# # Tail of the final RMS norm: the last token tile's normalisation split between the vector and scalar engines

A Trainium2 kernel in raw Bass, reviewed for correctness before it was run.

## The reference

~~~python
import math, functools
import jax, jax.numpy as jnp
from jax import lax
import numpy as np
D_MODEL = 1024
BATCH = 1
SEQ = 512
DEPTH = 2
CHUNK = 64
N_MIXERS = 4
HEAD_DIM = 64
ROT_DIM = HEAD_DIM // 4
ROPE_THETA = 500000.0
NORM_EPS = 1e-6
QBLK = 128
NEG_INF = -1e30
A_HEADS = D_MODEL // HEAD_DIM
A_KV_HEADS = 4
WINDOW = 128
WIN_CHUNKS = WINDOW // CHUNK
B_HEADS = D_MODEL // (2 * HEAD_DIM)
C_HEADS = D_MODEL // HEAD_DIM
C_LOOKBACK = 8
MAX_REL = 256
D_HEADS = D_MODEL // HEAD_DIM
D_KV_HEADS = 4
IDX_HEADS = 8
IDX_DIM = 64
TOPK_MAX = 256
D_FF = 2816
CONV_W = 3
A_IN = (A_HEADS + 2 * A_KV_HEADS) * HEAD_DIM
B_IN = 3 * B_HEADS * 2 * HEAD_DIM
C_IN = 3 * C_HEADS * HEAD_DIM
D_IN = (D_HEADS + 2 * D_KV_HEADS) * HEAD_DIM + IDX_HEADS * IDX_DIM + IDX_DIM + IDX_HEADS
kernel_name = 'hybrid_chunk_causal_interleaved_trunk'
def rms_norm(x, gain):
    xf = x.astype(jnp.float32)
    y = xf * lax.rsqrt(jnp.mean(xf * xf, axis=-1, keepdims=True) + NORM_EPS)
    return (y * gain.astype(jnp.float32)).astype(x.dtype)
def rope_tables(positions):
    inv_freq = jnp.power(ROPE_THETA, -jnp.arange(0, ROT_DIM, 2, dtype=jnp.float32) / ROT_DIM)
    ang = positions.astype(jnp.float32)[..., None] * inv_freq
    return jnp.cos(ang)[:, :, None, :], jnp.sin(ang)[:, :, None, :]
def apply_partial_rope(x, cos, sin):
    half = ROT_DIM // 2
    xr = x[..., :ROT_DIM].astype(jnp.float32)
    x1, x2 = xr[..., :half], xr[..., half:]
    rot = jnp.concatenate([x1 * cos - x2 * sin, x2 * cos + x1 * sin], axis=-1)
    return jnp.concatenate([rot.astype(x.dtype), x[..., ROT_DIM:]], axis=-1)
def chunk_band(x, n_chunks):
    nc = x.shape[0] // CHUNK
    xc = x.reshape((nc, CHUNK) + x.shape[1:])
    xp = jnp.pad(xc, [(n_chunks - 1, 0)] + [(0, 0)] * (xc.ndim - 1))
    idx = jnp.arange(nc)[:, None] + jnp.arange(n_chunks)[None, :]
    return xp[idx].reshape((nc, n_chunks * CHUNK) + x.shape[1:])
def band_valid(nc, n_chunks):
    src = jnp.arange(nc)[:, None] - (n_chunks - 1) + jnp.arange(n_chunks)[None, :]
    return jnp.repeat(src >= 0, CHUNK, axis=1)
def to_blocks(x):
    b, s = x.shape[:2]
    return jnp.moveaxis(x.reshape((b, s // QBLK, QBLK) + x.shape[2:]), 1, 0)
def from_blocks(y):
    nb, b, q = y.shape[:3]
    return jnp.moveaxis(y, 0, 1).reshape((b, nb * q) + y.shape[3:])
def sliding_sink_attention(h, w_in, sinks, w_out, cos, sin):
    b, s, _ = h.shape
    nc = s // CHUNK
    g = A_HEADS // A_KV_HEADS
    q, k, v = jnp.split(h @ w_in, [A_HEADS * HEAD_DIM, (A_HEADS + A_KV_HEADS) * HEAD_DIM], axis=-1)
    q = apply_partial_rope(q.reshape(b, s, A_HEADS, HEAD_DIM), cos, sin)
    k = apply_partial_rope(k.reshape(b, s, A_KV_HEADS, HEAD_DIM), cos, sin)
    v = v.reshape(b, s, A_KV_HEADS, HEAD_DIM)
    qc = q.reshape(b, nc, CHUNK, A_KV_HEADS, g, HEAD_DIM)
    band = functools.partial(chunk_band, n_chunks=WIN_CHUNKS)
    kb = jax.vmap(band)(k)
    vb = jax.vmap(band)(v)
    sc = jnp.einsum('bcqhgd,bckhd->bchgqk', qc, kb, preferred_element_type=jnp.float32) * HEAD_DIM ** -0.5
    valid = band_valid(nc, WIN_CHUNKS)[None, :, None, None, None, :]
    sc = jnp.where(valid, sc, NEG_INF)
    sink = jnp.broadcast_to(sinks.astype(jnp.float32).reshape(1, 1, A_KV_HEADS, g, 1, 1), sc.shape[:-1] + (1,))
    p = jax.nn.softmax(jnp.concatenate([sc, sink], axis=-1), axis=-1)[..., :-1]
    o = jnp.einsum('bchgqk,bckhd->bcqhgd', p.astype(v.dtype), vb)
    return o.reshape(b, s, A_HEADS * HEAD_DIM) @ w_out
def differential_attention(h, w_in, lam_q1, lam_k1, lam_q2, lam_k2, subln, w_out, cos, sin, lambda_init):
    b, s, _ = h.shape
    q, k, v = jnp.split(h @ w_in, 3, axis=-1)
    q = apply_partial_rope(q.reshape(b, s, B_HEADS * 2, HEAD_DIM), cos, sin).reshape(b, s, B_HEADS, 2, HEAD_DIM)
    k = apply_partial_rope(k.reshape(b, s, B_HEADS * 2, HEAD_DIM), cos, sin).reshape(b, s, B_HEADS, 2, HEAD_DIM)
    v = v.reshape(b, s, B_HEADS, 2 * HEAD_DIM)
    f32 = jnp.float32
    lam = (jnp.exp(jnp.sum(lam_q1.astype(f32) * lam_k1.astype(f32)))
           - jnp.exp(jnp.sum(lam_q2.astype(f32) * lam_k2.astype(f32))) + lambda_init)
    kchunk = jnp.arange(s) // CHUNK
    scale = HEAD_DIM ** -0.5
    def block(args):
        qb, n = args
        sc = jnp.einsum('bqhmd,bkhmd->bhmqk', qb, k, preferred_element_type=f32) * scale
        qchunk = (n * QBLK + jnp.arange(QBLK)) // CHUNK
        sc = jnp.where(kchunk[None, :] <= qchunk[:, None], sc, NEG_INF)
        p = jax.nn.softmax(sc, axis=-1)
        a = p[:, :, 0] - lam * p[:, :, 1]
        return jnp.einsum('bhqk,bkhe->bqhe', a.astype(v.dtype), v)
    o = from_blocks(lax.map(block, (to_blocks(q), jnp.arange(s // QBLK))))
    o = rms_norm(o, subln) * (1.0 - lambda_init)
    return o.reshape(b, s, B_HEADS * 2 * HEAD_DIM) @ w_out
def chunked_relpos_attention(h, w_in, rel_bias, w_out):
    b, s, _ = h.shape
    nc = s // CHUNK
    nband = C_LOOKBACK + 1
    q, k, v = [t.reshape(b, s, C_HEADS, HEAD_DIM) for t in jnp.split(h @ w_in, 3, axis=-1)]
    qpos = jnp.arange(CHUNK)[:, None]
    kpos = jnp.arange(nband * CHUNK)[None, :]
    rel = jnp.clip(C_LOOKBACK * CHUNK + qpos - kpos, -MAX_REL, MAX_REL) + MAX_REL
    bias = rel_bias.astype(jnp.float32)[:, rel]
    valid = band_valid(nc, nband)[:, None, None, :]
    scale = HEAD_DIM ** -0.5
    def one_sequence(args):
        qs, ks, vs = args
        qc = qs.reshape(nc, CHUNK, C_HEADS, HEAD_DIM)
        kb = chunk_band(ks, nband)
        vb = chunk_band(vs, nband)
        sc = jnp.einsum('cqhd,ckhd->chqk', qc, kb, preferred_element_type=jnp.float32) * scale + bias
        sc = jnp.where(valid, sc, NEG_INF)
        p = jax.nn.softmax(sc, axis=-1)
        o = jnp.einsum('chqk,ckhd->cqhd', p.astype(vs.dtype), vb)
        return o.reshape(s, C_HEADS * HEAD_DIM)
    o = lax.map(one_sequence, (q, k, v))
    return o @ w_out
def dsa_attention(h, w_in, idx_knorm, w_out, cos, sin):
    b, s, _ = h.shape
    g = D_HEADS // D_KV_HEADS
    topk = min(TOPK_MAX, s // 4)
    o1 = D_HEADS * HEAD_DIM
    o2 = o1 + D_KV_HEADS * HEAD_DIM
    o3 = o2 + D_KV_HEADS * HEAD_DIM
    o4 = o3 + IDX_HEADS * IDX_DIM
    o5 = o4 + IDX_DIM
    q, k, v, iq, ik, iw = jnp.split(h @ w_in, [o1, o2, o3, o4, o5], axis=-1)
    q = apply_partial_rope(q.reshape(b, s, D_HEADS, HEAD_DIM), cos, sin).reshape(b, s, D_KV_HEADS, g, HEAD_DIM)
    k = apply_partial_rope(k.reshape(b, s, D_KV_HEADS, HEAD_DIM), cos, sin)
    v = v.reshape(b, s, D_KV_HEADS, HEAD_DIM)
    iq = apply_partial_rope(iq.reshape(b, s, IDX_HEADS, IDX_DIM), cos, sin)
    ik = apply_partial_rope(rms_norm(ik, idx_knorm).reshape(b, s, 1, IDX_DIM), cos, sin)[:, :, 0]
    iw = iw.astype(jnp.float32) * IDX_HEADS ** -0.5
    kchunk = jnp.arange(s) // CHUNK
    gather = jax.vmap(lambda t, i: t[i])
    scale = HEAD_DIM ** -0.5
    def block(args):
        qb, iqb, iwb, n = args
        qchunk = (n * QBLK + jnp.arange(QBLK)) // CHUNK
        logits = jnp.einsum('bqhd,bkd->bqhk', iqb, ik, preferred_element_type=jnp.float32) * IDX_DIM ** -0.5
        score = jnp.einsum('bqh,bqhk->bqk', iwb, jax.nn.relu(logits))
        score = jnp.where(kchunk[None, None, :] <= qchunk[None, :, None], score, NEG_INF)
        _, sel = lax.top_k(score, topk)
        sel_valid = (sel // CHUNK) <= qchunk[None, :, None]
        ks = gather(k, sel)
        vs = gather(v, sel)
        sc = jnp.einsum('bqhgd,bqkhd->bhgqk', qb, ks, preferred_element_type=jnp.float32) * scale
        sc = jnp.where(sel_valid[:, None, None], sc, NEG_INF)
        p = jax.nn.softmax(sc, axis=-1)
        return jnp.einsum('bhgqk,bqkhd->bqhgd', p.astype(vs.dtype), vs)
    o = from_blocks(lax.map(block, (to_blocks(q), to_blocks(iq), to_blocks(iw), jnp.arange(s // QBLK))))
    return o.reshape(b, s, D_HEADS * HEAD_DIM) @ w_out
def conv_ffn(h, w_up, conv_w, conv_b, w_down):
    a, gate = jnp.split(h @ w_up, 2, axis=-1)
    a = lax.conv_general_dilated(a, conv_w[:, None, :], window_strides=(1,), padding=[(CONV_W - 1, 0)],
                                 dimension_numbers=('NWC', 'WIO', 'NWC'), feature_group_count=D_FF) + conv_b
    return (jax.nn.silu(a) * gate) @ w_down
def _n_layers_of(kind):
    return len(range(kind, DEPTH, N_MIXERS))
def setup_inputs(seed: int = 0) -> dict:
    key = jax.random.key(seed)
    ks = iter(jax.random.split(key, 32))
    f32 = jnp.float32
    def w(shape, fan_in):
        return jax.random.normal(next(ks), shape, f32) * fan_in ** -0.5
    def gain(shape):
        return 1.0 + 0.02 * jax.random.normal(next(ks), shape, f32)
    def small(shape, sc):
        return sc * jax.random.normal(next(ks), shape, f32)
    na, nb, nc, nd = (_n_layers_of(i) for i in range(N_MIXERS))
    x = jax.random.normal(next(ks), (BATCH, SEQ, D_MODEL), f32)
    offset = jax.random.randint(next(ks), (BATCH, 1), 0, 4096, dtype=jnp.int32)
    positions = (offset + jnp.arange(SEQ, dtype=jnp.int32)[None, :]).astype(jnp.int32)
    return {
        'x': x,
        'positions': positions,
        'attn_norm': gain((DEPTH, D_MODEL)),
        'ffn_norm': gain((DEPTH, D_MODEL)),
        'ffn_w_up': w((DEPTH, D_MODEL, 2 * D_FF), D_MODEL),
        'ffn_conv_w': w((DEPTH, CONV_W, D_FF), CONV_W),
        'ffn_conv_b': small((DEPTH, D_FF), 0.02),
        'ffn_w_down': w((DEPTH, D_FF, D_MODEL), D_FF),
        'a_w_in': w((na, D_MODEL, A_IN), D_MODEL),
        'a_sinks': small((na, A_HEADS), 0.5),
        'a_w_out': w((na, A_HEADS * HEAD_DIM, D_MODEL), A_HEADS * HEAD_DIM),
        'b_w_in': w((nb, D_MODEL, B_IN), D_MODEL),
        'b_lam_q1': small((nb, HEAD_DIM), 0.1),
        'b_lam_k1': small((nb, HEAD_DIM), 0.1),
        'b_lam_q2': small((nb, HEAD_DIM), 0.1),
        'b_lam_k2': small((nb, HEAD_DIM), 0.1),
        'b_subln': gain((nb, 2 * HEAD_DIM)),
        'b_w_out': w((nb, B_HEADS * 2 * HEAD_DIM, D_MODEL), B_HEADS * 2 * HEAD_DIM),
        'c_w_in': w((nc, D_MODEL, C_IN), D_MODEL),
        'c_rel_bias': small((nc, C_HEADS, 2 * MAX_REL + 1), 0.1),
        'c_w_out': w((nc, C_HEADS * HEAD_DIM, D_MODEL), C_HEADS * HEAD_DIM),
        'd_w_in': w((nd, D_MODEL, D_IN), D_MODEL),
        'd_idx_knorm': gain((nd, IDX_DIM)),
        'd_w_out': w((nd, D_HEADS * HEAD_DIM, D_MODEL), D_HEADS * HEAD_DIM),
        'final_norm': gain((D_MODEL,)),
    }
def reference(x, positions, attn_norm, ffn_norm, ffn_w_up, ffn_conv_w, ffn_conv_b, ffn_w_down,
              a_w_in, a_sinks, a_w_out, b_w_in, b_lam_q1, b_lam_k1, b_lam_q2, b_lam_k2, b_subln, b_w_out,
              c_w_in, c_rel_bias, c_w_out, d_w_in, d_idx_knorm, d_w_out, final_norm):
    cos, sin = rope_tables(positions)
    for i in range(DEPTH):
        j, kind = divmod(i, N_MIXERS)
        h = rms_norm(x, attn_norm[i])
        if kind == 0:
            y = sliding_sink_attention(h, a_w_in[j], a_sinks[j], a_w_out[j], cos, sin)
        elif kind == 1:
            lambda_init = 0.8 - 0.6 * math.exp(-0.3 * i)
            y = differential_attention(h, b_w_in[j], b_lam_q1[j], b_lam_k1[j], b_lam_q2[j], b_lam_k2[j],
                                       b_subln[j], b_w_out[j], cos, sin, lambda_init)
        elif kind == 2:
            y = chunked_relpos_attention(h, c_w_in[j], c_rel_bias[j], c_w_out[j])
        else:
            y = dsa_attention(h, d_w_in[j], d_idx_knorm[j], d_w_out[j], cos, sin)
        x = x + y
        x = x + conv_ffn(rms_norm(x, ffn_norm[i]), ffn_w_up[i], ffn_conv_w[i], ffn_conv_b[i], ffn_w_down[i])
    return rms_norm(x, final_norm)
_drawn_inputs = setup_inputs
def setup_inputs(seed=0):
    import zlib
    import numpy as np
    out = dict(_drawn_inputs(seed))
    spreads = {}
    factors = {'attn_norm': 2.726,
     'ffn_conv_b': 3.625,
     'a_sinks': 64.0,
     'b_lam_q2': 190.151,
     'b_subln': 49.122,
     'final_norm': 23.215}
    for name, (base, spread) in spreads.items():
        noise = np.random.default_rng([zlib.crc32(name.encode()), seed]).standard_normal(out[name].shape)
        drawn = base * np.exp(spread * noise) if base else spread * noise
        out[name] = __import__('jax').numpy.asarray(drawn.astype(out[name].dtype))
    for name, factor in factors.items():
        out[name] = (out[name] * factor).astype(out[name].dtype)
    return out
~~~

## The kernel before

This version passed the check below.

Parts that the change does not touch are left out, as marked.

~~~python
from contextlib import ExitStack
from itertools import chain
import math
import concourse.bass as bass
from concourse import mybir
P = 128
T = 512
NT = T // P
D = 1024
KC = D // P
HD = 64
UW = 384
F = 2816
FB = F // P
CONVW = 3
EPS = 1e-6
NEG = -1e30
SCALE = HD ** -0.5
THETA, ROT = 500000.0, HD // 4
HALF = ROT // 2
LAMBDA_INIT = 0.8 - 0.6 * math.exp(-0.3 * 1)
TWO_PI_PARTS = (6.28125, 0.0019350051879882812, 3.019916050561733e-07)
ROUND = 12582912.0
PI_BELOW = 3.1415925
UA, UB = 4, 8
FIRST_BACK = 3
OB, ODC = 4, 2
PHASES = {}
# ... lines 29 to 38 left out
ORDER = list(PHASES)
PER_UNIT_B = 3 + 4 * 4
R_CONVW, R_CONVB, R_ATTN, R_FFN, R_SUBLN, R_ALL = 0, 66, 88, 96, 104, 105
CONSTS = 1 + HALF + 4 + 10
ALU = mybir.AluOpType
ACT = mybir.ActivationFunctionType
AX = mybir.AxisListType
# ... lines 46 to 49 left out
class Chain:
    def __init__(self, eng, sem):
        self.eng, self.sem, self.base, self.k = eng, sem, 0, 0
    def link(self, ins):
        ins.then_inc(self.sem, 1)
        self.k += 1
        self.eng.wait_ge(self.sem, self.base + self.k)
    def mark(self, ins):
        ins.then_inc(self.sem, 1)
# ... lines 59 to 65 left out
def trunk(nc, x, positions, attn_norm, ffn_norm, ffn_w_up, ffn_conv_w, ffn_conv_b, ffn_w_down,
# ... lines 67 to 69 left out
    with ctx:
        def sb(name, shape, dt=F32, stack=ctx):
            return stack.enter_context(nc.sbuf_tensor(name, shape, dt))
        def sem(name):
            return ctx.enter_context(nc.semaphore(name))
# ... lines 75 to 124 left out
        with ExitStack() as st:
            x_tok = sb("x_tok", [P, NT, D], F32, st)
            grow = sb("grow", [KC, P], F32, st)
            vrow = sb("vrow", [P, 2, P], F32, st)
# ... lines 129 to 139 left out
        ps = ctx.enter_context(nc.psum_tensor("ps", [P, 8, T], F32))
        PJ, TB, OBK = (0, 1), 6, 7
        OUT_BANKS = ((0, 1, TB, 3), (0, 1, 2, 3))
        OUT_AHEAD = (6, 7)
# ... lines 144 to 177 left out
        hlo_done = sem("hlo_done")
        proj_done = sem("proj_done")
        proj_out = sem("proj_out")
        rope_done = sem("rope_done")
        vlo_done = sem("vlo_done")
        vhi2_done = sem("vhi2_done")
        vlo2_done = sem("vlo2_done")
        tr_done = sem("tr_done")
        thi_done = sem("thi_done")
        tlo_done = sem("tlo_done")
        ptr_done = sem("ptr_done")
        phi_done = sem("phi_done")
        plo_done = sem("plo_done")
        s_done = sem("s_done")
        nb_done = sem("nb_done")
        exp_done = sem("exp_done")
        p_done = sem("p_done")
        pv_done = sem("pv_done")
        ohi_done = sem("ohi_done")
        olo_done = sem("olo_done")
        osq_done = sem("osq_done")
        oms_done = sem("oms_done")
        oln_done = sem("oln_done")
        orstd_done = sem("orstd_done")
        otmp_done = sem("otmp_done")
        oproj_done = sem("oproj_done")
        up_done = sem("up_done")
        conv_done = sem("conv_done")
        silu_done = sem("silu_done")
        u_done = sem("u_done")
        uhi_done = sem("uhi_done")
        ulo_done = sem("ulo_done")
        down_used = sem("down_used")
        down_done = sem("down_done")
        y_sq = sem("y_sq")
        y_based = sem("y_based")
        y_ln = sem("y_ln")
        y_root = sem("y_root")
        y_out = sem("y_out")
        gain_end_landed = sem("gain_end_landed")
        gain_landed = sem("gain_landed")
        half_landed = sem("half_landed")
        stored = sem("stored")
        dve_self = sem("dve_self")
        def first_x(kc, t=None):
            if t is None:
                return ps[:, 4 + kc // 2, (kc % 2) * 2 * P:(kc % 2 + 1) * 2 * P]
            return ps[:, 4 + kc // 2, (kc % 2 * 2 + t % 2) * P:(kc % 2 * 2 + t % 2 + 1) * P]
        def pair_cols(pair):
            return slice(pair * 2 * P, (pair + 1) * 2 * P)
        def qk_bank(u, c):
            return (TB, 2, 3)[c] if isinstance(u, int) and u == 0 else TB
        def pj(u, t):
            return t if isinstance(u, int) and u == 0 else PJ[t % 2]
        def values(kind, dst, s, t, bank):
            src = ps[:, bank, 2 * P:UW]
            if kind == "B":
                return dst[:, s, t, :], src
            return (dst[:, s, t, :].rearrange("p (c d) -> p c d", c=2),
                    src[:, HD:].unsqueeze(1).broadcast_to((P, 2, HD)))
        def probs(kind, dst, t):
            if kind == "B":
                n = (t + 1) * P
                return dst[:, t % 2, 0:n], ps[:, s_bank(t), 0:n]
            return dst[:, 0, :], ps[:, s_bank(t), :]
        def outputs_a(dst, u, t, e):
            rows = slice(e * HD, (e + 1) * HD)
            src = ps[:, OBK, :].rearrange("p (j e c q) -> p e c j q", j=2, e=2, c=2)
            return (dst[rows, 2 * u:2 * u + 2, t * P:(t + 1) * P].rearrange("p c (j q) -> p c j q", j=2),
                    src[rows, e, :, :, :])
        def keys_of(tensor, rows, t, j):
            blocks = tensor[rows, 2, :].rearrange("p (b k) -> p b k", b=2 * NT)
            step = NT if j or t == 0 else NT - 1
            return blocks[:, t:t + step + 1:step, :]
        def keys_by_parity(ap):
            return ap.rearrange("p (par t k) -> p t par k", par=2, t=NT)
        def shifted(kept, tensor, u, half):
            rows = slice(half * HD, (half + 1) * HD)
            return (kept[rows, 1, 0:(NT - 1) * P].rearrange("p (t d) -> p t d", t=NT - 1),
# ... lines 257 to 259 left out
        block = ctx.enter_context(nc.Block())
        def first(ph):
            return PHASES[ph][0]
        def n_blocks(ph):
# ... lines 264 to 276 left out
        QFILLS = {"A": 3, "B": 2}
        FILL0 = {"A": 0, "B": UA * 3}
        NORM = {"A": 0, "F0": 1, "B": 2, "F1": 3}
        PHASE = {"A": "attnA", "B": "attnB"}
# ... lines 281 to 284 left out
        def layer(ph):
            return 0 if first(ph) < first("attnB") else 1
        def wait_used(eng, ph, i):
            l = layer(ph)
# ... lines 289 to 294 left out
            elif isinstance(i, int) and i == FB - 1:
                eng.wait_ge(down_done, KC * (l + 1))
            else:
                eng.wait_ge(down_used, i + ((FB - 1) * l + 1))
        @block.sync
        def _(sp):
            xv = x.rearrange("b (t p) d -> p (b t) d", p=P)
            for t in range(2):
                sp.dma_start(x_tok[:, t, :], xv[:, t, :]).then_inc(x_landed[t], 16)
            def load_attn(ph, s, i, chunks, signal):
                w, qw, kvw = (a_w_in, 256, 64) if ph == "attnA" else (b_w_in, P, P)
                wv = w[0].rearrange("(k p) n -> p k n", p=P)
                rv = raw[:, s, :].rearrange("p (k n) -> p k n", k=KC)
                sp.dma_start(rv[:, chunks, 0:qw], wv[:, chunks, bass.ds(i * qw, qw)]).then_inc(signal, 16)
                for side in range(2):
                    at = qw + side * kvw
                    sp.dma_start(rv[:, chunks, at:at + kvw],
                                 wv[:, chunks, bass.ds(i * kvw + (D if side == 0 else v_at(ph)), kvw)])\
                      .then_inc(signal, 16)
            def load(ph, s, turn, wait):
                i = 2 * turn + s
                if wait == "own":
                    sp.wait_ge(lo_done, part_done(ph, i - 2))
                elif wait == "before":
                    q = ORDER[ORDER.index(ph) - 1]
                    sp.wait_ge(lo_done, part_done(q, n_blocks(q) - 2 + s))
                if ph[:4] == "attn":
                    load_attn(ph, s, i, slice(0, KC), raw_landed[s])
                elif ph[:3] == "out":
                    w = a_w_out if ph == "outA" else b_w_out
                    wv = w[0].rearrange("(k p) n -> p k n", p=P)
                    rv = raw[:, s, 0:cols(ph)].rearrange("p (k n) -> p k n", k=KC)
                    sp.dma_start(rv, wv[:, :, bass.ds(i * ODC * P, ODC * P)])\
                      .then_inc(raw_landed[s], 16)
                elif ph[:2] == "up":
                    wv = ffn_w_up[int(ph[2])].rearrange("(k p) n -> p k n", p=P)
                    rv = raw[:, s, 0:cols(ph)].rearrange("p (k g n) -> p k g n", k=KC, g=2)
                    for g in range(2):
                        sp.dma_start(rv[:, :, g, :], wv[:, :, bass.ds(i * P + g * F, P)])\
                          .then_inc(raw_landed[s], 16)
                else:
                    wv = ffn_w_down[int(ph[4])].rearrange("(f p) n -> p f n", p=P)
                    sp.dma_start(raw[:, s, 0:D], wv[:, bass.ds(i, 1), :])\
                      .then_inc(raw_landed[s], 16)
            def v_at(ph):
                return D + 256 if ph == "attnA" else 2 * D
            def vectors(l):
                n = CONVW * FB
                sp.dma_start(vrow[R_CONVW:R_CONVW + n, l, :],
                             ffn_conv_w[l].rearrange("c (f p) -> (c f) p", p=P)).then_inc(vec_landed, 16)
                sp.dma_start(vrow[R_CONVB:R_CONVB + FB, l, :],
                             ffn_conv_b[l].rearrange("(f p) -> f p", p=P)).then_inc(vec_landed, 16)
                sp.dma_start(vrow[R_ATTN:R_ATTN + KC, l, :],
                             attn_norm[l].rearrange("(f p) -> f p", p=P)).then_inc(vec_landed, 16)
                sp.dma_start(vrow[R_FFN:R_FFN + KC, l, :],
                             ffn_norm[l].rearrange("(f p) -> f p", p=P)).then_inc(vec_landed, 16)
            load_attn("attnA", 0, 0, slice(0, KC // 2), half_landed)
            load_attn("attnA", 0, 0, slice(KC // 2, KC), raw_landed[0])
            for t in range(2, NT):
                sp.dma_start(x_tok[:, t, :], xv[:, t, :]).then_inc(x_landed[t], 16)
            load("attnA", 1, 0, None)
            vectors(0)
            vectors(1)
            sp.dma_start(vrow[R_SUBLN:R_SUBLN + 1, 1, :], b_subln).then_inc(vec_landed, 16)
            sp.dma_start(sink_in[:, :], a_sinks.partition_broadcast(P)).then_inc(sink_landed, 16)
            for i, v in enumerate((b_lam_q1, b_lam_k1, b_lam_q2, b_lam_k2)):
                sp.dma_start(lam[:, i, :], v.partition_broadcast(P)).then_inc(lam_landed, 16)
            for ph in ORDER:
                for s in range(2):
                    if ph != ORDER[0]:
                        load(ph, s, 0, "before")
                if ph == "up1":
                    sp.wait_ge(olo_done, NT * UA + UB)
                    sp.dma_start(gain_end.rearrange("p a b -> p (a b)"), final_norm.partition_broadcast(P))\
                      .then_inc(gain_end_landed, 16)
                if n_blocks(ph) == 4:
                    for s in range(2):
                        load(ph, s, 1, "own")
                else:
                    with sp.Fori(1, n_blocks(ph) // 2) as r:
                        for s in range(2):
                            load(ph, s, r, "own")
            ov = out.rearrange("b (t p) d -> p (b t) d", p=P)
            half = D // 2
            for b in range(2 * NT):
                sp.wait_ge(y_out, b + 1)
                at = slice(b % 2 * half, (b % 2 + 1) * half)
                sp.dma_start(ov[:, b // 2, at], x_tok[:, b // 2, at]).then_inc(stored, 16)
            sp.wait_ge(stored, 16 * 2 * NT)
        @block.gpsimd
        def _(pool):
            pool.memset(ident[:, :], 0.0).then_inc(const_done, 1)
            pool.wait_ge(const_done, 1)
            pool.affine_select(out=ident[:, :], in_=ident[:, :], compare_op=ALU.not_equal, fill=1.0,
                               base=0, pattern=[[-1, P]], channel_multiplier=1).then_inc(ident_done, 1)
            for i in range(HALF):
                pool.memset(invf[:, i:i + 1], inv_freq(i)).then_inc(const_done, 1)
            pool.memset(ones_d[:, :], 1.0 / D).then_inc(const_done, 1)
            pool.memset(eps[:, :], EPS).then_inc(const_done, 1)
            pool.memset(mask_q[:, :], 0.0).then_inc(const_done, 1)
            pool.memset(mask_k[:, :], 0.0).then_inc(const_done, 1)
            pool.wait_ge(const_done, 1 + HALF + 4)
            for row in (0, HD):
                pool.memset(mask_q[row:row + 1, 0:HD], 1.0).then_inc(const_done, 1)
                pool.memset(mask_q[row + 32:row + 33, HD:P], 1.0).then_inc(const_done, 1)
                pool.memset(mask_k[row:row + 1, 0:HD], NEG).then_inc(const_done, 1)
                pool.memset(mask_k[row:row + 1, 3 * HD:4 * HD], NEG).then_inc(const_done, 1)
                pool.memset(mask_k[row + 32:row + 33, 0:2 * HD], NEG).then_inc(const_done, 1)
            pool.wait_ge(const_done, CONSTS)
        @block.tensor
        def _(pe):
            def hi_lo(out_, a_hi, a_lo, b_hi, b_lo, start, stop):
                pe.matmul(out_, a_lo, b_hi, start=start, stop=False)
                pe.matmul(out_, a_hi, b_lo, start=False, stop=False)
                return pe.matmul(out_, a_hi, b_hi, start=False, stop=stop)
            pe.wait_ge(ident_done, 1)
            def keep_running(k):
                for _ in range(k):
                    pe.transpose(ps[:, 3, 0:P], ident[:, :], ident[:, :])
            keep_running(12)
            pe.wait_ge(pos_done, 1)
            pe.transpose(ps[:, 0, 0:NT], pos_f[:, :], ident[0:NT, 0:NT]).then_inc(posT_tr, 1)
            pe.wait_ge(gain_landed, 16)
            pe.transpose(ps[:, 1, 0:KC], grow[:, :], ident[0:KC, 0:KC]).then_inc(posT_tr, 1)
            for t in range(2):
                pe.wait_ge(x_landed[t], 16)
                for kc in range(KC):
                    ins = pe.transpose(first_x(kc, t), x_tok[:, t, kc * P:(kc + 1) * P], ident[:, :])
                    if t == 1:
                        ins.then_inc(x_tr0, 1)
# ... lines 425 to 441 left out
            def projection(kind, u, s, tiles):
# ... lines 443 to 452 left out
                for t, kc in order:
                    tok = slice(t * P, (t + 1) * P)
                    if kc == 0 and not first_unit:
                        unit1 = isinstance(u, int) and u == 1 and t < 2
                        pe.wait_ge(vlo_done, tile0 + (t - NT + 1 if unit1 else t - 1))
# ... lines 458 to 759 left out
            def down_pair(l, r, is_first, is_last):
# ... lines 761 to 768 left out
                for s, dc in order:
# ... lines 770 to 781 left out
                    if is_last and s == 1:
                        ins.then_inc(down_done, 1)
                    elif dc == (3 if is_first and s == 0 else KC - 1):
                        ins.then_inc(down_used, 1)
# ... lines 786 to 790 left out
            def down_tok_pair(r, is_first, is_last):
# ... lines 792 to 802 left out
                for s, t in order:
# ... lines 804 to 811 left out
                    for h in range(2):
# ... lines 813 to 815 left out
                        if is_last and s == 1:
                            ins.then_inc(down_done, 1)
                    if not (is_last and s == 1) and (s, t) == [x for x in order if x[0] == s][-1]:
                        ins.then_inc(down_used, 1)
# ... lines 820 to 846 left out
        def _(act):
            def high(ph, s, turn, used=None, c=0, wait=None):
# ... lines 849 to 854 left out
                if c == 0 if wait is None else wait:
                    act.wait_ge(raw_landed[s], landed(ph, s, turn) if isinstance(turn, int)
                                else turn * (16 * PHASES[ph][3]) + landed(ph, s, 0))
                act.activation(w_hi[:, s, at], raw[:, s, at], ACT.Copy).then_inc(hi_done, 1)
            def high_after(ph, b, c=0):
                if b + 2 < n_blocks(ph):
# ... lines 861 to 866 left out
            def gained(norm, dc, gain):
                act.wait_ge(x_ready, KC * norm + dc + 1)
                act.activation(h_hi[:, dc, :], xT[:, dc, :], ACT.Copy, scale=gain).then_inc(hhi_done, 1)
            def square(norm, dc):
                if KC * (norm - 1) + dc >= 2:
                    act.wait_ge(ss_done, KC * (norm - 1) + dc - 1)
                act.activation(sq[:, dc % 2, :], xT[:, dc, :], ACT.Square).then_inc(sq_done, 1)
            def rsqrt(norm, dst, src, scale=1.0):
                if norm != NORM["A"]:
                    act.wait_ge(ms_done, norm)
                act.activation(dst, src, ACT.Ln, bias=eps[:, :], scale=scale).then_inc(ln_done, 1)
                act.wait_ge(ln_done, norm + 1)
                act.activation(dst, dst, ACT.Exp, scale=-0.5).then_inc(rstd_done, 1)
            def take(kind, u, s, t):
                n = u * NT + (NT * UNIT0[kind] + t)
# ... lines 882 to 891 left out
                dst, src = values(kind, v_hi, s, t, b)
                act.activation(dst, src, ACT.Copy, scale=scale).then_inc(proj_out, 1)
            def high_qk(kind, u, c):
                act.wait_ge(tr_done, fill_no(kind, u, c))
# ... lines 896 to 898 left out
                elif kind == "A":
                    dst, src = head_queries(qt_hi)[:, :, c, :], src.rearrange("p (g q) -> p g q", g=2 * NT)
                act.activation(dst, src, ACT.Copy).then_inc(thi_done, 1)
            def shift_v(u):
                act.wait_ge(proj_out, NT * (u + 1))
                if u:
                    act.wait_ge(pv_done, NT * u)
                for half in range(2):
                    dst, src = shifted(pt_hi, v_hi, u, half)
                    act.activation(dst, src.bitcast(F32), ACT.Copy).then_inc(vhi2_done, 1)
            def high_p(kind, u, t):
                act.wait_ge(ptr_done, tile_no(kind, u, t))
                act.activation(*probs(kind, pt_hi, t), ACT.Copy).then_inc(phi_done, 1)
            def exps_a(u, t):
                act.wait_ge(nb_done, NT * u + t + 1)
# ... lines 914 to 1042 left out
            def high_u(l, s, f):
                act.wait_ge(u_done, f + (FB * l + 1))
                act.activation(u_hi[:, s, :], u_all[:, bass.ds(f, 1), :], ACT.Copy).then_inc(uhi_done, 1)
            def silu(l, s, f):
                act.wait_ge(conv_done, f + (FB * l + 1))
# ... lines 1048 to 1082 left out
            def rsqrt_head(u):
                act.wait_ge(oms_done, u + 1)
                act.activation(rstd[:, :], ps[:, TB, :], ACT.Ln, bias=eps[:, :], scale=float(D // P))\
                   .then_inc(oln_done, 1)
                act.wait_ge(oln_done, u + 1)
                act.activation(rstd[:, :], rstd[:, :], ACT.Exp, scale=-0.5).then_inc(orstd_done, 1)
            def high_out_b(u):
                act.wait_ge(otmp_done, u + 1)
                act.activation(ot_hi[:, bass.ds(u, 1), :], htmp[:, 0, :], ACT.Copy).then_inc(ohi_done, 1)
            def unit_b(u, s, more=True, more2=True):
                before = not (isinstance(u, int) and u == 0)
                def weights(c):
                    if isinstance(u, int) and u == UB - 1:
# ... lines 1096 to 1109 left out
                weights(1)
                high_p("B", u, 1)
                if more:
                    take("B", u + 1, 1 - s, 2)
                weights(2)
                exps_b(u, 2)
                if more:
                    take("B", u + 1, 1 - s, 3)
                weights(3)
                if more:
                    high_qk("B", u + 1, 0)
                high_p("B", u, 2)
                exps_b(u, 3)
                if more:
                    high_qk("B", u + 1, 1)
                high_p("B", u, 3)
                if more:
                    exps_b(u + 1, 0)
                if isinstance(u, int) and u == UB - 2:
                    high_whole("attnB", UB - 1)
                act.wait_ge(pv_done, tile_no("B", u, NT - 1))
                act.activation(sq[:, 0, :], ps[:, OBK, :], ACT.Square).then_inc(osq_done, 1)
                if more2:
                    take("B", u + 2, s, 0)
            for t in range(NT):
                take("B", 0, 0, t)
            first_scores("B", exps_b)
            unit_b(0, 0)
            unit_b(1, 1)
            with act.Fori(1, UB // 2 - 1) as r:
                for s in range(2):
                    unit_b(r * 2 + s, s)
            unit_b(UB - 2, 0, more2=False)
            unit_b(UB - 1, 1, more=False, more2=False)
            rsqrt_head(UB - 1)
            high_out_b(UB - 1)
            after_out(1)
            feed_forward(1)
            for t in range(NT):
                for h in range(2):
                    act.wait_ge(down_done, KC + 2 * t + h + 1)
                    act.activation(sq[:, h, :], ps[:, 2 * t + h, :], ACT.Square,
                                   accum_out=y_ss[:, t, h:h + 1]).then_inc(y_sq, 1)
                act.wait_ge(y_sq, 2 * t + 2)
                act.wait_ge(y_based, t + 1)
                act.activation(y_rstd[:, t:t + 1], y_ss[:, t, 1:2], ACT.Ln, bias=y_bias[:, t:t + 1],
                               scale=1.0 / D).then_inc(y_ln, 1)
                act.wait_ge(y_ln, t + 1)
                act.activation(y_rstd[:, t:t + 1], y_rstd[:, t:t + 1], ACT.Exp, scale=-0.5).then_inc(y_root, 1)
        @block.vector
        def _(dve):
            own = Chain(dve, dve_self)
            def low_w(ph, s, i, c=0):
                if c >= parts(ph):
                    return
                n = cols(ph) // parts(ph)
                at = slice(c * n, (c + 1) * n)
                dve.wait_ge(hi_done, part_done(ph, i, turn_of(ph, i, c)))
                dve.tensor_tensor(w_lo[:, s, at], raw[:, s, at], w_hi[:, s, at].bitcast(F32),
                                  ALU.subtract).then_inc(lo_done, 1)
            def low_after(ph, b, c=0):
                if b + 2 < n_blocks(ph):
                    low_w(ph, b % 2, b + 2, c)
                elif ph != ORDER[-1]:
                    low_w(ORDER[ORDER.index(ph) + 1], b % 2, b % 2, c)
            def low_whole(ph, b):
                for c in range(4):
                    low_after(ph, b, c)
            def add_squares(norm, dc):
                n = KC * (norm - 1) + dc
                dve.wait_ge(sq_done, n + 1)
                if dc == 0:
                    dve.tensor_copy(ssacc[:, :], sq[:, 0, :]).then_inc(ss_done, 1)
                    return
                if n:
                    dve.wait_ge(ss_done, n)
                dve.tensor_tensor(ssacc[:, :], ssacc[:, :], sq[:, dc % 2, :], ALU.add)\
                   .then_inc(ss_done, 1)
            def low_h(norm, kc, gain):
                dve.wait_ge(hhi_done, KC * norm + kc + 1)
                dve.scalar_tensor_tensor(out=h_lo[:, kc, :], in0=xT[:, kc, :], scalar=gain,
                                         in1=h_hi[:, kc, :].bitcast(F32), op0=ALU.mult,
                                         op1=ALU.subtract).then_inc(hlo_done, 1)
            def rope(kind, u):
                nh = 6 if kind == "A" else 4
                x_ = qk[:, :, 0:nh * HD].rearrange("p t (h d) -> p t h d", h=nh)
                c = cos16[:, :, :].unsqueeze(2)
                s = sin16[:, :, :].unsqueeze(2)
                a, b = ropeA[:, :, 0:nh, :], ropeB[:, :, 0:nh, :]
                lo, hi = slice(0, HALF), slice(HALF, ROT)
                dve.wait_ge(proj_out, u * NT + (NT * (UNIT0[kind] + 1)))
                own.mark(dve.tensor_tensor(a, x_[:, :, :, 0:ROT], c.broadcast_to((P, NT, nh, ROT)), ALU.mult))
                own.mark(dve.tensor_tensor(b[:, :, :, lo], x_[:, :, :, hi],
                                           s[:, :, :, lo].broadcast_to((P, NT, nh, HALF)), ALU.mult))
                own.link(dve.tensor_tensor(b[:, :, :, hi], x_[:, :, :, lo],
                                           s[:, :, :, hi].broadcast_to((P, NT, nh, HALF)), ALU.mult))
                dve.tensor_tensor(x_[:, :, :, 0:ROT], a, b, ALU.add).then_inc(rope_done, 1)
            def low_v(kind, u, s, t):
                dve.wait_ge(proj_out, u * NT + (NT * UNIT0[kind] + t + 1))
                b = pj(u, t)
                dst, src = values(kind, v_lo, s, t, b)
                dve.scalar_tensor_tensor(out=dst, in0=src, scalar=rstd_tok[:, t:t + 1],
                                         in1=values(kind, v_hi, s, t, b)[0].bitcast(F32), op0=ALU.mult,
                                         op1=ALU.subtract).then_inc(vlo_done, 1)
            def low_qk(kind, u, c):
# ... lines 1215 to 1235 left out
            def maxima_a(u, t):
# ... lines 1237 to 1241 left out
                own.link(dve.scalar_tensor_tensor(out=nb[:, t, :], in0=den[:, t, :], scalar=SCALE,
                                                  in1=sink, op0=ALU.mult, op1=ALU.min))
                dve.tensor_tensor(sd[:, t, :], nb[:, t, :], sink, ALU.subtract).then_inc(nb_done, 1)
            def divide_a(u, t):
                dve.wait_ge(exp_done, NT * u + t + 1)
                own.link(dve.tensor_tensor(den[:, t, :], rowsum[:, t, :], es[:, t, :], ALU.add))
                own.link(dve.reciprocal(rden[:, t, :], den[:, t, :]))
                p = prob[:, t % 2, 0:T].rearrange("p (h k) -> p h k", h=4)
                r = rden[:, t, :].unsqueeze(2).broadcast_to((P, 4, P))
                dve.tensor_tensor(p, p, r, ALU.mult).then_inc(p_done, 1)
            def maxima_b(u, t):
                n = (t + 1) * P
                dve.wait_ge(s_done, u * NT + (NT * UNIT0["B"] + t + 1))
                own.link(dve.tensor_reduce(den[:, t, 0:2], ps[:, s_bank(t):s_bank(t) + 2, 0:n], AX.X,
                                           ALU.max, negate=True))
                dve.tensor_scalar(nb[:, t, 0:2], den[:, t, 0:2], SCALE, None, ALU.mult)\
                   .then_inc(nb_done, 1)
            def combine_b(u, t):
                n = (t + 1) * P
                dve.wait_ge(exp_done, u * NT + (NT * UNIT0["B"] + t + 1))
                own.link(dve.reciprocal(rden[:, t, 0:2], rowsum[:, t, 0:2]))
                own.link(dve.tensor_scalar(rden[:, t, 2:3], rden[:, t, 1:2], neglam[:, :], None, ALU.mult))
                p0, p1 = prob[:, t % 2, 0:n], prob[:, t % 2, T:T + n]
                own.link(dve.tensor_scalar(p1, p1, rden[:, t, 2:3], None, ALU.mult))
                dve.scalar_tensor_tensor(out=p0, in0=p0, scalar=rden[:, t, 0:1], in1=p1, op0=ALU.mult,
                                         op1=ALU.add).then_inc(p_done, 1)
            dve.wait_ge(pos_landed, 16)
            dve.tensor_copy(pos_f[:, :], pos_i[:, :]).then_inc(pos_done, 1)
# ... lines 1270 to 1418 left out
            def add_to_stream(norm, done, n, banks, gain, weights):
                late = KC + 1 if norm == NORM["B"] else 2 if gain else 1
                for dc in range(KC + late):
                    if dc < KC:
                        dve.wait_ge(done, n + dc + 1)
                        dve.tensor_tensor(xT[:, dc, :], xT[:, dc, :], ps[:, banks[dc % len(banks)], :],
                                          ALU.add).then_inc(x_ready, 1)
                    if gain and 1 <= dc <= KC:
                        low_h(norm, dc - 1, vecT[:, gain[0], gain[1] + dc - 1:gain[1] + dc])
# ... lines 1428 to 1441 left out
            def gate(l, s, f):
# ... lines 1443 to 1446 left out
                own.link(dve.tensor_tensor(a, ps[:, 2 * s, :], rstd[:, :], ALU.mult))
                own.link(dve.tensor_scalar(c, a, w(R_CONVW + 2 * FB), w(R_CONVB), ALU.mult, ALU.add))
                own.link(dve.scalar_tensor_tensor(out=c[:, 1:], in0=a[:, 0:T - 1], scalar=w(R_CONVW + FB),
                                                  in1=c[:, 1:], op0=ALU.mult, op1=ALU.add))
                dve.scalar_tensor_tensor(out=c[:, 2:], in0=a[:, 0:T - 2], scalar=w(R_CONVW),
                                         in1=c[:, 2:], op0=ALU.mult, op1=ALU.add).then_inc(conv_done, 1)
                dve.wait_ge(conv_done, f + (FB * l + 1))
                own.link(dve.tensor_tensor(a, ps[:, 2 * s + 1, :], rstd[:, :], ALU.mult))
                dve.wait_ge(silu_done, f + (FB * l + 1))
                dve.tensor_tensor(u_all[:, bass.ds(f, 1), :].rearrange("p a b -> p (a b)"), gated[:, s, :],
                                  a, ALU.mult).then_inc(u_done, 1)
            def feed_forward(l):
                up, down = f"up{l}", f"down{l}"
# ... lines 1460 to 1478 left out
                if l == 0:
                    add_to_stream(NORM["B"], down_done, 0, range(KC), (1, R_ATTN), weights)
                    low_whole(down, FB - 1)
            after_out(0)
            feed_forward(0)
            def norm_head(u):
                dve.wait_ge(orstd_done, u + 1)
                dve.scalar_tensor_tensor(out=htmp[:, 0, :], in0=ps[:, OBK, :], scalar=gainB[:, :],
                                         in1=rstd[:, :], op0=ALU.mult, op1=ALU.mult).then_inc(otmp_done, 1)
            def low_out_b(u):
                dve.wait_ge(ohi_done, u + (NT * UA + 1))
# ... lines 1490 to 1492 left out
            def unit_b(u, s, more=True, more2=True):
                before = not (isinstance(u, int) and u == 0)
                def weights(c):
                    if isinstance(u, int) and u == UB - 1:
# ... lines 1497 to 1515 left out
                weights(2)
                combine_b(u, 2)
                if more:
                    low_v("B", u + 1, 1 - s, 3)
                    rope("B", u + 1)
                maxima_b(u, 3)
                if more:
                    low_qk("B", u + 1, 0)
                weights(3)
                low_p("B", u, 2)
                if more:
                    low_qk("B", u + 1, 1)
                combine_b(u, 3)
                if more:
                    maxima_b(u + 1, 0)
                low_p("B", u, 3)
                if more:
                    combine_b(u + 1, 0)
                    maxima_b(u + 1, 1)
                if isinstance(u, int) and u == UB - 2:
                    low_whole("attnB", UB - 1)
                if more2:
                    low_v("B", u + 2, s, 0)
            first_scores("B", maxima_b, combine_b)
            unit_b(0, 0)
            unit_b(1, 1)
            with dve.Fori(1, UB // 2 - 1) as r:
                own.enter(r, PER_UNIT_B * 2, 1)
                for s in range(2):
                    unit_b(r * 2 + s, s)
            own.leave(UB // 2 - 1)
            unit_b(UB - 2, 0, more2=False)
            unit_b(UB - 1, 1, more=False, more2=False)
            norm_head(UB - 1)
            low_out_b(UB - 1)
            after_out(1)
            feed_forward(1)
            def base(t):
                dve.wait_ge(y_sq, 2 * t + 1)
                dve.tensor_scalar(y_bias[:, t:t + 1], y_ss[:, t, 0:1], 1.0 / D, EPS, ALU.mult, ALU.add)\
                   .then_inc(y_based, 1)
            dve.wait_ge(gain_end_landed, 16)
            base(0)
            for t in range(NT):
                dve.wait_ge(y_root, t + 1)
                for h in range(2):
                    dve.scalar_tensor_tensor(out=x_tok[:, t, h * T:(h + 1) * T], in0=ps[:, 2 * t + h, :],
                                             scalar=y_rstd[:, t:t + 1], in1=gain_end[:, h, :], op0=ALU.mult,
                                             op1=ALU.mult).then_inc(y_out, 1)
                if t + 1 < NT:
                    base(t + 1)
def inv_freq(i):
    import numpy as np
    return float(np.power(np.float32(THETA), np.float32(-2.0 * i / ROT), dtype=np.float32))
_INS = ["x", "positions", "attn_norm", "ffn_norm", "ffn_w_up", "ffn_conv_w", "ffn_conv_b", "ffn_w_down",
        "a_w_in", "a_sinks", "a_w_out", "b_w_in", "b_lam_q1", "b_lam_k1", "b_lam_q2", "b_lam_k2",
        "b_subln", "b_w_out", "final_norm"]
def kernel(**inputs):
    import numpy as _np
    import concourse.bacc as _bacc
    from concourse import mybir as _mybir
    from concourse.bass_utils import run_bass_kernel_spmd as _run
    nc = _bacc.Bacc("TRN2", target_bir_lowering=False, num_devices=1)
    arrays, args = {}, []
    for name in _INS:
        a = _np.ascontiguousarray(inputs[name])
        arrays[f"in_{name}"] = a
        args.append(nc.dram_tensor(f"in_{name}", a.shape, _mybir.dt.from_np(a.dtype),
                                   kind="ExternalInput").ap())
    args.append(nc.dram_tensor("out_0", (1, T, D), _mybir.dt.float32, kind="ExternalOutput").ap())
    trunk(nc, *args)
    r = _run(nc, [arrays], core_ids=[0])
    return r.results[0]["out_0"]
~~~

## The change

The change shortens the serial tail after the last down-projection matmul. While the last PSUM bank is still being accumulated, the vector engine multiplies the first half of the last token tile by the final gain into `x_tok`. Once the root is known, the scalar engine scales that half in place while the vector engine finishes the other half. The last tile's squares are taken in the order second half, first half, and each next tile's `base` moves between the two output halves so that the scalar engine waits less.

~~~diff
--- before.py
+++ after.py
@@ -213,8 +213,10 @@
         y_based = sem("y_based")
         y_ln = sem("y_ln")
         y_root = sem("y_root")
         y_out = sem("y_out")
+        y_gained = sem("y_gained")
+        y_out_act = sem("y_out_act")
         gain_end_landed = sem("gain_end_landed")
         gain_landed = sem("gain_landed")
         half_landed = sem("half_landed")
         stored = sem("stored")
@@ -376,9 +378,12 @@
                             load(ph, s, r, "own")
             ov = out.rearrange("b (t p) d -> p (b t) d", p=P)
             half = D // 2
             for b in range(2 * NT):
-                sp.wait_ge(y_out, b + 1)
+                if b == 2 * NT - 2:
+                    sp.wait_ge(y_out_act, 1)
+                else:
+                    sp.wait_ge(y_out, min(b + 1, 2 * NT - 1))
                 at = slice(b % 2 * half, (b % 2 + 1) * half)
                 sp.dma_start(ov[:, b // 2, at], x_tok[:, b // 2, at]).then_inc(stored, 16)
             sp.wait_ge(stored, 16 * 2 * NT)
         @block.gpsimd
@@ -1145,18 +1150,24 @@
             high_out_b(UB - 1)
             after_out(1)
             feed_forward(1)
             for t in range(NT):
-                for h in range(2):
+                for h in (range(2) if t < NT - 1 else (1, 0)):
                     act.wait_ge(down_done, KC + 2 * t + h + 1)
+                    if t == NT - 1 and h == 0:
+                        act.wait_ge(y_gained, 1)
                     act.activation(sq[:, h, :], ps[:, 2 * t + h, :], ACT.Square,
                                    accum_out=y_ss[:, t, h:h + 1]).then_inc(y_sq, 1)
                 act.wait_ge(y_sq, 2 * t + 2)
                 act.wait_ge(y_based, t + 1)
-                act.activation(y_rstd[:, t:t + 1], y_ss[:, t, 1:2], ACT.Ln, bias=y_bias[:, t:t + 1],
+                second = 1 if t < NT - 1 else 0
+                act.activation(y_rstd[:, t:t + 1], y_ss[:, t, second:second + 1], ACT.Ln, bias=y_bias[:, t:t + 1],
                                scale=1.0 / D).then_inc(y_ln, 1)
                 act.wait_ge(y_ln, t + 1)
                 act.activation(y_rstd[:, t:t + 1], y_rstd[:, t:t + 1], ACT.Exp, scale=-0.5).then_inc(y_root, 1)
+            act.wait_ge(y_root, NT)
+            act.activation(x_tok[:, NT - 1, 0:T], x_tok[:, NT - 1, 0:T], ACT.Copy,
+                           scale=y_rstd[:, NT - 1:NT]).then_inc(y_out_act, 1)
         @block.vector
         def _(dve):
             own = Chain(dve, dve_self)
             def low_w(ph, s, i, c=0):
@@ -1551,20 +1562,26 @@
             after_out(1)
             feed_forward(1)
             def base(t):
                 dve.wait_ge(y_sq, 2 * t + 1)
-                dve.tensor_scalar(y_bias[:, t:t + 1], y_ss[:, t, 0:1], 1.0 / D, EPS, ALU.mult, ALU.add)\
+                first = 0 if t < NT - 1 else 1
+                dve.tensor_scalar(y_bias[:, t:t + 1], y_ss[:, t, first:first + 1], 1.0 / D, EPS, ALU.mult, ALU.add)\
                    .then_inc(y_based, 1)
             dve.wait_ge(gain_end_landed, 16)
             base(0)
             for t in range(NT):
+                if t == NT - 2:
+                    dve.wait_ge(down_done, KC + 2 * (NT - 1) + 1)
+                    dve.tensor_tensor(x_tok[:, NT - 1, 0:T], ps[:, 2 * NT - 2, :], gain_end[:, 0, :],
+                                      ALU.mult).then_inc(y_gained, 1)
                 dve.wait_ge(y_root, t + 1)
                 for h in range(2):
-                    dve.scalar_tensor_tensor(out=x_tok[:, t, h * T:(h + 1) * T], in0=ps[:, 2 * t + h, :],
-                                             scalar=y_rstd[:, t:t + 1], in1=gain_end[:, h, :], op0=ALU.mult,
-                                             op1=ALU.mult).then_inc(y_out, 1)
-                if t + 1 < NT:
-                    base(t + 1)
+                    if not (t == NT - 1 and h == 0):
+                        dve.scalar_tensor_tensor(out=x_tok[:, t, h * T:(h + 1) * T], in0=ps[:, 2 * t + h, :],
+                                                 scalar=y_rstd[:, t:t + 1], in1=gain_end[:, h, :], op0=ALU.mult,
+                                                 op1=ALU.mult).then_inc(y_out, 1)
+                    if t + 1 < NT and h == 0:
+                        base(t + 1)
 def inv_freq(i):
     import numpy as np
     return float(np.power(np.float32(THETA), np.float32(-2.0 * i / ROT), dtype=np.float32))
 _INS = ["x", "positions", "attn_norm", "ffn_norm", "ffn_w_up", "ffn_conv_w", "ffn_conv_b", "ffn_w_down",
~~~

## The check

The check is the build for the chip, then a run in the instruction-level simulator with its race detector on. The run must end, and the outputs must be finite and agree with the reference within bounds. The ways it can end:

A. it passes
B. a data race: two accesses to the same memory (SBUF, PSUM or DRAM) that nothing orders, a PSUM bank conflict among them
C. a semaphore race: a wait that different increments can meet, or an increment or clear that is not ordered with a wait and can change what the wait sees
D. deadlock or hang: instructions wait on each other for ever, whether the build finds the cycle, the simulator stops, or the run times out
E. NaN or inf turns up in an output or on the way
F. wrong values: finite, but they differ from the reference by more than the check allows
G. a read of memory that was never written or still holds another tile's data, or an access out of bounds
H. the build refuses the kernel: no space, an operand or instruction that the hardware rules do not allow, or a check of the builder such as low-precision accumulation
I. the chip stops the program with an error

## The review, before the run

Constants: NT = 4, KC = 8, T = 512. Tile t, half h sits in PSUM bank 2t+h and is complete at `down_done` = 8+2t+h+1. All the `down_done` increments for these banks come from the tensor engine, in that order. The earlier version already relied on this.

**PSUM bank 6 (new sharing).** The vector engine reads it after `dve.wait_ge(down_done, KC + 2 * (NT - 1) + 1)`, which is 15, the value bank 6 needs. The tensor engine may then be writing bank 7, a different bank. The scalar engine also reads bank 6, but only after `act.wait_ge(y_gained, 1)`, which the vector read raises on completion. The Trainium skill's PSUM page counts even two simultaneous reads of one bank and quadrant as a collision, so this wait is needed, and it is there.

**Other banks.** Bank 7 is squared by the scalar engine after `down_done` 16. The vector engine reads it after `y_root` 4, which follows that square. The scalar engine's last `Copy` touches only SBUF. Tiles 0 to 2 keep their old order.

**`x_tok[:, 3, 0:T]`.** The vector engine writes it and raises `y_gained`. The scalar engine waited for that before its bank-6 square, then rewrites the half in place and raises `y_out_act`. The store of b = 6 waits for `y_out_act`. The vector engine's last write is the other half, so the bytes are disjoint.

**Semaphore counts.** `y_out` gets 2+2+2+1 = 7. Stores 0 to 5 wait for 1 to 6, b = 6 skips it, and b = 7 waits for `min(8, 7)` = 7. `y_gained` and `y_out_act` get one increment and need one. `y_sq` still gets 8, `y_based` 4, `y_root` 4 and `stored` 128. Each has its increments from one engine in order (`stored` from one DMA queue, waited on only at the full count).

**Swapped halves of tile 3.** The seventh `y_sq` is now h = 1. `base(3)` waits for 7 and reads column `first` = 1. The `Ln` waits for 8 and reads column `second` = 0. Each half is counted once.

**Deadlock.** The `y_gained` multiply comes after `y_root` 2 and needs only the tensor engine. `base(3)` needs the bank-7 square, which precedes the `y_gained` wait on the scalar engine. That square needs tile 2's `Ln`, hence `base(2)`, issued in the t = 1 trip. Then `y_root` 4 needs `base(3)` and `y_gained`, both issued earlier. There is no cycle.

**Same-engine hazards.** `act.wait_ge(y_root, NT)` covers the read of `y_rstd` as a scale just after `Exp` writes it. `Ln` and `Exp` keep their waits. The repeated `sq` slots are separated by the `y_sq` wait before each `Ln`.

**Operands.** The new `tensor_tensor` has one PSUM and one SBUF input, both [128, 512] fp32. `ACT.Copy` with a scale argument is already used in `gained` and `take`. The local `first` in `base` shadows the outer function only inside `base`, which never calls it.

**Numerics.** (y·gain)·rstd replaces (y·rstd)·gain, a rounding-level difference.

**Least trust: what `x_tok` overlays.** It is allocated on the inner stack `st`, so later tensors may share its bytes. Its last tile used to be written only after `y_root` 4; now half of it is written while bank 7's matmuls still read the down-phase operands and the scalar engine may be writing `sq`. The allocations are not shown. However, `x_tok[:, 0, :]` was already written under six unfinished banks and active squares, so the buffer was already reused during the live down phase. Attention tensors, or `u_all` once consumed, would be finished by `down_done` 15. Only an overlay of a live operand or `sq` on tile 3 alone would break this, which is unlikely.

Chances: A 92%, B 3.5%, C 1%, D 1%, E 0.3%, F 1%, G 0.5%, H 0.5%, I 0.2%.

Forecast: A.

## The result

The version passed the check. It also gave the right result on a Trainium2 chip.

## An earlier try

An earlier version of this change failed with a data race:

~~~text
PsumBankConflict: PSUM bank conflict (core 0): Activation READ(ps) and the earlier DVE READ(ps) both use PSUM bank 6, partitions 0-31, and nothing orders them: the earlier instruction is DVE instruction #1173 and engine Activation is only synchronized with DVE instructions through #1171. Two engines may not access one 2048-byte PSUM bank within the same 32-partition quadrant at the same time, reads included and whether or not their bytes overlap (here partitions 0-127 on DVE and 0-127 on Activation): the bank is one single-ported RAM per partition and the hardware does not arbitrate. On trn2 the NEFF runs to completion and NRT reports TRAINIUM_NC_ERROR_TYPE_PSUM_COLLISION (NRT_EXEC_COMPLETED_WITH_ERR, code 1004), a colliding read can return corrupted data and a colliding Activation or DVE write is mostly dropped; measured for every pairing of a PE write, an Activation read or write and a DVE read or write in one block, clean across quadrants and across banks. Order the two with a semaphore wait, or put them on different banks. (neuron-cc's scheduler fences such pairs, in a pass concourse does not run; Tile serializes the accesses to each PSUM bank.)
[cut]
~~~

From that version to this one:

~~~diff
--- before.py
+++ after.py
@@ -1145,30 +1145,32 @@
                 for s in range(2):
                     unit_b(r * 2 + s, s)
             unit_b(UB - 2, 0, more2=False)
             unit_b(UB - 1, 1, more=False, more2=False)
             rsqrt_head(UB - 1)
             high_out_b(UB - 1)
             after_out(1)
             feed_forward(1)
             for t in range(NT):
-                for h in range(2):
+                for h in (range(2) if t < NT - 1 else (1, 0)):
                     act.wait_ge(down_done, KC + 2 * t + h + 1)
+                    if t == NT - 1 and h == 0:
+                        act.wait_ge(y_gained, 1)
                     act.activation(sq[:, h, :], ps[:, 2 * t + h, :], ACT.Square,
                                    accum_out=y_ss[:, t, h:h + 1]).then_inc(y_sq, 1)
                 act.wait_ge(y_sq, 2 * t + 2)
                 act.wait_ge(y_based, t + 1)
-                act.activation(y_rstd[:, t:t + 1], y_ss[:, t, 1:2], ACT.Ln, bias=y_bias[:, t:t + 1],
+                second = 1 if t < NT - 1 else 0
+                act.activation(y_rstd[:, t:t + 1], y_ss[:, t, second:second + 1], ACT.Ln, bias=y_bias[:, t:t + 1],
                                scale=1.0 / D).then_inc(y_ln, 1)
                 act.wait_ge(y_ln, t + 1)
                 act.activation(y_rstd[:, t:t + 1], y_rstd[:, t:t + 1], ACT.Exp, scale=-0.5).then_inc(y_root, 1)
             act.wait_ge(y_root, NT)
-            act.wait_ge(y_gained, 1)
             act.activation(x_tok[:, NT - 1, 0:T], x_tok[:, NT - 1, 0:T], ACT.Copy,
                            scale=y_rstd[:, NT - 1:NT]).then_inc(y_out_act, 1)
         @block.vector
         def _(dve):
             own = Chain(dve, dve_self)
             def low_w(ph, s, i, c=0):
                 if c >= parts(ph):
                     return
                 n = cols(ph) // parts(ph)
@@ -1555,19 +1557,20 @@
             own.leave(UB // 2 - 1)
             unit_b(UB - 2, 0, more2=False)
             unit_b(UB - 1, 1, more=False, more2=False)
             norm_head(UB - 1)
             low_out_b(UB - 1)
             after_out(1)
             feed_forward(1)
             def base(t):
                 dve.wait_ge(y_sq, 2 * t + 1)
-                dve.tensor_scalar(y_bias[:, t:t + 1], y_ss[:, t, 0:1], 1.0 / D, EPS, ALU.mult, ALU.add)\
+                first = 0 if t < NT - 1 else 1
+                dve.tensor_scalar(y_bias[:, t:t + 1], y_ss[:, t, first:first + 1], 1.0 / D, EPS, ALU.mult, ALU.add)\
                    .then_inc(y_based, 1)
             dve.wait_ge(gain_end_landed, 16)
             base(0)
             for t in range(NT):
                 if t == NT - 2:
                     dve.wait_ge(down_done, KC + 2 * (NT - 1) + 1)
                     dve.tensor_tensor(x_tok[:, NT - 1, 0:T], ps[:, 2 * NT - 2, :], gain_end[:, 0, :],
                                       ALU.mult).then_inc(y_gained, 1)
                 dve.wait_ge(y_root, t + 1)
~~~

## Which parts matter

Each of these was run through the same check:

- the change without its part at lines 380 to 380 (from `sp.wait_ge(y_out, b + 1)`) of the kernel before: failed with a data race ("RaceCondition: Single-core race (core 0) / READ(x_tok) without proper synchronization with prior op WRITE(x_tok) which is Activation instruction #804, but this READ is only synchronized with Activation instructions through #803. The current op is SDMA packets on HWDGE queue of SP (qSPDynamicHW) engines 0,1,2,3,4,5,6,7,8,9,10,11,12,13,14,15 (#204 on engine 0). / Prior Instruction I-5217 : ACT Activation wait:S[y_root]>=4 out=[dt.float32@x_tok_set+3072:[[4096, 128], [1, 512]]] in=[dt.float32@x_tok_set+3072:[[4096, 128], [1, 512]], 0, dt.float32@sd_set+7:[[")
- the change without its part at lines 1555 to 1566 (from `dve.tensor_scalar(y_bias[:, t:t + 1], y_ss[:, t, 0:1], 1.0 / D, EPS, A`) of the kernel before: deadlocked ("DeadlockException: Deadlock detected! / simulate(): machine quiescent with 9 timeline(s) still parked — deadlock: /   core 0 I-353: parked on SemWait { wait: SyncWait { sync_type: semaphore, id: 176, ant_name: Some("y_out_act"), wait_mode: sem_ge_imm, wait_value: Some(1), wait_reg: None }, receive_overhead_ns: 0 }")

## Why

**PSUM bank 6, two readers.** This is the riskiest place, and the earlier try settles it. The vector engine's new multiply and the scalar engine's `Square` both read `ps[:, 6, :]`, and both become ready at `down_done` 15 (8 + 6 + 1). A matmul count orders each reader against the tensor engine, but not the two readers against each other.

The earlier try had `act.wait_ge(y_gained, 1)` only before the final `Copy`, after the square. The tool reported a bank 6 conflict between an Activation read and "the earlier DVE READ(ps)", with Activation "only synchronized with DVE instructions through #1171" and the DVE read at #1173.

The vector code counts out the same way. From the t = 1 trip into t = 2 it issues `base(2)`, the h = 1 output, then the multiply. The scalar engine's last link to the vector engine was `y_based` 3 from `base(2)`, two instructions before the multiply.

This version puts the wait directly before the square of h = 0, so the read has completed when the square starts. The Trainium skill's PSUM page says that reads against reads collide too, so sharing a bank without writing it is no defence.

**Swapped halves.** Tile 3 is squared in the order `(1, 0)`, so the bank 7 square does not stand behind the `y_gained` wait. The seventh `y_sq` is now h = 1, so `base(3)` must read column 1 (`first`) and the `Ln` column 0 (`second`), as they do. Changing only one of these would read a column not yet ordered or count one half twice. That slip alone was not run.

**The store of the half that the scalar engine finishes.** `y_out` now gets 7 increments. Store b = 6 waits on `y_out_act` and store b = 7 on `min(b + 1, 2 * NT - 1)` = 7. With the old wait kept, the run failed with a race: the SP DMA read `x_tok` synchronised only through Activation #803, while the write at offset 3072 (3 × 1024, tile 3, first half) was #804. `y_out` 7 comes from the vector engine's other half, whose last wait was for `y_root` 4, raised by the `Exp` just before the `Copy`. The old b = 7 wait for 8 could not be met either, but the race was reported first.

**Who raises `y_gained`.** In code order, the holder is the vector multiply at the start of the t = 2 trip, before its wait for `y_root` 3. The waiter is the scalar engine's h = 0 square of tile 3, after the `Exp` of tile 2 that raises `y_root` 3. The multiply waits for `down_done` 15 and otherwise stands behind the earlier vector instructions, whose waits on the scalar engine (the latest are `y_root` 2 and `y_sq` 5) are met before that square, so there is no cycle.

With the whole vector part left out, nothing raises `y_gained`. The scalar engine stops there and never reaches the `Copy`, and SP stays on `y_out_act`, the parked wait the tool named.

**In-place rewrite.** The scalar engine already waited for `y_gained`, so the multiply's write to `x_tok` is complete before the `Copy`. The guard `if not (t == NT - 1 and h == 0)` keeps the vector engine from writing that half again. Without it, that write would run against the `Copy` (not run).

**Not settled.** No run isolates the column swap, the guard or `act.wait_ge(y_root, NT)`. What shares bytes with `x_tok` is in lines left out; the pass, not the printed code, says that nothing live is hit. Whether the tail became shorter is not shown.

## On a chip

The result states that this version also gave the right result on a Trainium2 chip, so the simulator's pass was borne out there. By the Trainium skill's PSUM page, an unordered pair on bank 6 whose accesses overlap in time can show on the chip as status 1004 and corrupted reads; a right result from one timing would not alone prove the ordering, which rests on the race detector and the waits in the code. No timing is shown.

## The review in hindsight

The review was right, and its paragraph on PSUM bank 6 decided it: it found that the vector multiply and the scalar square share bank 6, that read against read counts as a collision, and that `act.wait_ge(y_gained, 1)` stands before the square. The earlier try failed at exactly that point with the wait in a later place.

Of its counts (`y_out` 7, store b = 6 on `y_out_act`, store b = 7 on 7), the first left-out run confirms the wait of store b = 6 by failing without it; the other two rest on the code and the pass. Its chain for `y_gained` matches the second. It counted the swapped columns and found each half used once.

There is one small gap. It did not say that `dve.wait_ge(gain_end_landed, 16)` stands before the loop and so covers the new early read of `gain_end`. It placed least trust in the memory shared with `x_tok`, which the printed lines could not close; the pass did.

## What to carry to other kernels

When work is moved earlier onto a second engine, list every reader and writer of the PSUM bank it touches, and check that a wait stands before the other engine's next access to the bank, not only before the use of the result. Two reads of one bank in the same 32-partition quadrant on different engines need an order as much as a read and a write do.

When the last producer of an output changes engine, recount the old semaphore's total, and move the store's wait to the semaphore of the instruction that writes last. When two halves change order, check which one each count of a shared semaphore now stands for, and that every reader takes the matching column.
